# A change to a kernel

A Trainium2 kernel in Tile. Each change is traced through the code before it is run; then its result is given, and at the end why.

## The inputs

From the reference program:

~~~python
D_MODEL = 1024
BATCH = 1
SEQ = 2048
DEPTH = 1
CHUNK = 64
Q_BLOCK = 128
HEAD_DIM = 64
N_DIFF_HEADS = 4
DIFF_V_DIM = 2 * HEAD_DIM
N_SB_HEADS = 8
DIFF_WIDTH = N_DIFF_HEADS * DIFF_V_DIM
SB_WIDTH = N_SB_HEADS * HEAD_DIM
MIX_WIDTH = DIFF_WIDTH + SB_WIDTH
DIFF_QK_WIDTH = N_DIFF_HEADS * 2 * HEAD_DIM
IN_SPLITS = (DIFF_QK_WIDTH, 2 * DIFF_QK_WIDTH, 2 * DIFF_QK_WIDTH + DIFF_WIDTH,
             2 * DIFF_QK_WIDTH + DIFF_WIDTH + SB_WIDTH,
             2 * DIFF_QK_WIDTH + DIFF_WIDTH + 2 * SB_WIDTH)
IN_WIDTH = 2 * DIFF_QK_WIDTH + DIFF_WIDTH + 3 * SB_WIDTH
D_FF = 4 * D_MODEL
EPS = 1e-6
NEG_INF = -1e30
kernel_name = "hymba_diffattn_stickbreak_sqrelu_block"
_first_inputs = setup_inputs
_narrow_inputs = setup_inputs
_drawn_inputs = setup_inputs
def setup_inputs(seed: int = 0) -> dict:
    key = jax.random.key(seed)
    ks = jax.random.split(key, 16)
    f32 = jnp.float32
    def nrm(k, shape, scale):
        return jax.random.normal(k, shape, f32) * scale
    return {
        "x": nrm(ks[0], (BATCH, SEQ, D_MODEL), 1.0),
        "norm1_g": 1.0 + nrm(ks[1], (DEPTH, D_MODEL), 0.02),
        "w_in": nrm(ks[2], (DEPTH, D_MODEL, IN_WIDTH), D_MODEL ** -0.5),
        "lambda_q1": nrm(ks[3], (DEPTH, HEAD_DIM), 0.1),
        "lambda_k1": nrm(ks[4], (DEPTH, HEAD_DIM), 0.1),
        "lambda_q2": nrm(ks[5], (DEPTH, HEAD_DIM), 0.1),
        "lambda_k2": nrm(ks[6], (DEPTH, HEAD_DIM), 0.1),
        "diff_subln_g": 1.0 + nrm(ks[7], (DEPTH, DIFF_V_DIM), 0.02),
        "sb_norm_g": 1.0 + nrm(ks[8], (DEPTH, HEAD_DIM), 0.02),
        "w_out": nrm(ks[9], (DEPTH, MIX_WIDTH, D_MODEL), MIX_WIDTH ** -0.5),
        "norm2_g": 1.0 + nrm(ks[10], (DEPTH, D_MODEL), 0.02),
        "w_up": nrm(ks[11], (DEPTH, D_MODEL, D_FF), D_MODEL ** -0.5),
        "w_down": nrm(ks[12], (DEPTH, D_FF, D_MODEL), D_FF ** -0.5),
        "final_norm_g": 1.0 + nrm(ks[13], (D_MODEL,), 0.02),
    }
def setup_inputs(seed=0):
    import zlib
    import numpy as np
    out = dict(_first_inputs(seed))
    spreads = {}
    factors = {'lambda_q1': 4.432,
     'lambda_k1': 3.215,
     'lambda_q2': 8.0,
     'diff_subln_g': 5.95,
     'sb_norm_g': 5.28,
     'norm2_g': 3.766,
     'final_norm_g': 2.733}
    for name, (base, spread) in spreads.items():
        noise = np.random.default_rng([zlib.crc32(name.encode()), seed]).standard_normal(out[name].shape)
        drawn = base * np.exp(spread * noise) if base else spread * noise
        out[name] = __import__('jax').numpy.asarray(drawn.astype(out[name].dtype))
    for name, factor in factors.items():
        out[name] = (out[name] * factor).astype(out[name].dtype)
    return out
def setup_inputs(seed=0):
    out = dict(_narrow_inputs(seed))
    wider = {'lambda_q2': 12.0, 'diff_subln_g': 4.01, 'sb_norm_g': 4.01, 'final_norm_g': 3.07}
    for name, times in wider.items():
        mean = out[name].mean()
        out[name] = (mean + times * (out[name] - mean)).astype(out[name].dtype)
    return out
def setup_inputs(seed=0):
    import zlib
    import numpy as np
    out = dict(_drawn_inputs(seed))
    spreads = {}
    factors = {'lambda_q2': 8.0}
    for name, (base, spread) in spreads.items():
        noise = np.random.default_rng([zlib.crc32(name.encode()), seed]).standard_normal(out[name].shape)
        drawn = base * np.exp(spread * noise) if base else spread * noise
        out[name] = __import__('jax').numpy.asarray(drawn.astype(out[name].dtype))
    for name, factor in factors.items():
        out[name] = (out[name] * factor).astype(out[name].dtype)
    return out
~~~

## The kernel

This version passes the check below. Parts that the changes do not touch are left out, as marked.

~~~python
import math
from contextlib import ExitStack
import concourse.bass as bass
import concourse.tile as tile
from concourse import mybir
from concourse._compat import with_exitstack
from concourse.masks import make_identity
F32 = mybir.dt.float32
F32R = mybir.dt.float32r
BF16 = mybir.dt.bfloat16
AF = mybir.ActivationFunctionType
ALU = mybir.AluOpType
PSUM = bass.MemoryType.PSUM
DRAM = bass.MemoryType.DRAM
P = 128
S = 2048
D = 1024
DB = D // P
DFF = 4096
TW = 512
NT = S // TW
NG = 8
NDIFF = 4
NHEADS = 12
EPS = 1e-6
LAMBDA_INIT = 0.8 - 0.6 * math.exp(-0.0)
BIG = 1.0e30
FW = 2
HW = 1024
TLS = False
WLOOK = 2
SLOOK = 2
WRB = 3
WPB = 2
XSG = 5
VD = 4
VDEF = 4
BAL = 1
CW = 1024
RW = "tile"
LAG = 3
ATB = 4
KB = 4
VB = 5
PSS = 2
PST = 3
PSO = 1
PSP = 2
ROWB = 6
TMPB = 5
LA_D = 1
LA_S = 3
MARG = 0.3
DEL_D = 0.6
DEL_S = 0.1
ALR = 0
MSD = 24
def f32(ap):
    return ap.bitcast(F32)
@with_exitstack
def hybrid_block(ctx, tc, xT, n1g, w_in, lq1, lk1, lq2, lk2, subg, sbg, w_out, n2g, w_up, w_down, fg, outT):
    nc = tc.nc
    PE, V, A, G = nc.tensor, nc.vector, nc.scalar, nc.gpsimd
    const = ctx.enter_context(tc.tile_pool(name="const", bufs=1))
    dram = ctx.enter_context(tc.tile_pool(name="dram", bufs=1, space=DRAM))
    small = ctx.enter_context(tc.tile_pool(name="small", bufs=6))
    ident = const.tile([P, P], F32, name="ident")
    make_identity(nc, ident)
    identb = const.tile([P, P], BF16, name="identb")
    ones = const.tile([P, P], F32, name="ones")
    G.memset(ones, 1.0)
    sel = const.tile([P, 4], F32, name="sel")
    G.memset(sel, 0.0)
# ... lines 74 to 76 left out
    selr = const.tile([P, 4], F32R, name="selr")
    V.tensor_copy(selr, sel)
    def load_vec(src, name, shape):
        t = const.tile(shape, F32, name=name)
        nc.sync.dma_start(t, src)
        return t
    g1t = load_vec(n1g, "g1t", [P, DB])
    g2t = const.tile([P, DB], F32, name="g2t")
    gft = const.tile([P, DB], F32, name="gft")
    gain_d = const.tile([P, 1], F32, name="gain_d")
    gain_s = const.tile([P, 1], F32, name="gain_s")
    neg_lam = const.tile([P, 1], F32, name="neg_lam")
    def late_consts():
# ... lines 90 to 92 left out
        V.tensor_scalar(out=gain_d, in0=gain_d, scalar1=1.0 - LAMBDA_INIT, scalar2=None, op0=ALU.mult)
        nc.sync.dma_start(gain_s[0:64], sbg)
        nc.sync.dma_start(gain_s[64:128], sbg)
        le = const.tile([P, 2], F32, name="le")
        for n, (qv, kv_) in enumerate(((lq1, lk1), (lq2, lk2))):
            qt = small.tile([P, 64], F32, name="lqt", bufs=1)
            kt = small.tile([P, 64], F32, name="lkt", bufs=1)
# ... lines 100 to 103 left out
        A.activation(out=le, in_=le, func=AF.Exp)
        V.tensor_tensor(out=neg_lam, in0=le[:, 1:2], in1=le[:, 0:1], op=ALU.subtract)
        V.tensor_scalar(out=neg_lam, in0=neg_lam, scalar1=-LAMBDA_INIT, scalar2=None, op0=ALU.add)
    k_scr = [[dram.tile([P, 1024], F32, name=f"ks{t}_{g}") for g in range(NG)] for t in range(NT - 1)]
    v_scr = [[dram.tile([P, 1024], F32, name=f"vs{t}_{g}") for g in range(NG)] for t in range(NT - 1)]
    o_scr = [[dram.tile([P, TW], F32, name=f"os{t}_{g}") for g in range(NG)] for t in range(NT)]
    ms_scr = [dram.tile([NHEADS, TW], F32, name=f"ms{t}") for t in range(NT)]
    l_scr = [[dram.tile([TW], F32, name=f"ls{t}_{g}") for g in range(NDIFF)] for t in range(NT)]
    r_scr = [dram.tile([NHEADS, TW], F32, name=f"rs{t}") for t in range(NT)]
    h_scr = [[dram.tile([P, TW], F32, name=f"hs{t}_{d}") for d in range(DB)] for t in range(NT)]
    wrp = ctx.enter_context(tc.tile_pool(name="wrp", bufs=WRB))
    wp = ctx.enter_context(tc.tile_pool(name="wp", bufs=WPB))
    xp = ctx.enter_context(tc.tile_pool(name="xp", bufs=1))
    bcp = ctx.enter_context(tc.tile_pool(name="bcp", bufs=1))
    tpa = ctx.enter_context(tc.tile_pool(name="tpa", bufs=TMPB))
    ps_p = ctx.enter_context(tc.tile_pool(name="ps_p", bufs=PSP, space=PSUM))
    sqs0 = bcp.tile([P, TW], F32, name="sqs0")
    rb2 = []
    def rsqrt(v, n, p=P):
        s = small.tile([P, 64], F32, name="rs_s", bufs=1)[:p, :n]
        r = small.tile([P, 64], F32, name="rs_r", bufs=1)[:p, :n]
        t = small.tile([P, 64], F32, name="rs_t", bufs=1)[:p, :n]
        A.activation(out=s, in_=v, func=AF.Sqrt)
        V.reciprocal(out=r, in_=s)
        V.tensor_tensor(out=t, in0=r, in1=r, op=ALU.mult)
        V.tensor_tensor(out=t, in0=t, in1=v, op=ALU.mult)
        V.tensor_scalar(out=t, in0=t, scalar1=-0.5, scalar2=1.5, op0=ALU.mult, op1=ALU.add)
        V.tensor_tensor(out=r, in0=r, in1=t, op=ALU.mult)
        return r
    def rstd_rows(sq, out, dg, pool=None, tag="pp"):
        nb = TW // P
        pool = pool or ps_p
        ps = pool.tile([P, TW], F32, tag=tag, name="ps_sum")
        for b in range(nb):
            PE.matmul(ps[:, b:b + 1], lhsT=sq[:, b * P:(b + 1) * P], rhs=ones[:, 0:1], start=True, stop=True)
        v = small.tile([P, nb], F32, name="rs_v")
        V.tensor_scalar(out=v, in0=ps[:, 0:nb], scalar1=1.0 / D, scalar2=EPS, op0=ALU.mult, op1=ALU.add)
        r = rsqrt(v, nb)
        for b in range(nb):
            V.tensor_scalar(out=dg[:, b * P:(b + 1) * P], in0=ident, scalar1=r[:, b:b + 1], scalar2=None, op0=ALU.mult)
        yield
        ps2 = pool.tile([P, TW], F32, tag=tag, name="ps_bc")
        PE.matmul(ps2, lhsT=ones, rhs=dg, start=True, stop=True)
        A.copy(out, ps2)
    light = [A]
    def copy(out, in_):
        if light[0] is A:
            A.copy(out, in_)
        else:
            V.tensor_copy(out, in_)
    def subtract(out, in0, in1):
        (G if light[0] is A else V).tensor_tensor(out=out, in0=in0, in1=in1, op=ALU.subtract)
    def load_w(src, pool, tag, parts=1):
        wr = wrp.tile([P, D], F32, tag="wr", name="wr")
        if len(src.shape) == 3:
            src = src.rearrange("p a c -> p (a c)")
        n = D // parts
        for c in range(0, D, n):
            nc.sync.dma_start(wr[:, c:c + n], src[:, c:c + n])
        return wr, pool, tag, n
    def split_w(wr, pool, tag, n):
        wh = pool.tile([P, D], F32R, tag=tag + "h", name=tag + "h")
        wl = pool.tile([P, D], F32R, tag=tag + "l", name=tag + "l")
        for c in range(0, D, n):
            copy(wh[:, c:c + n], wr[:, c:c + n])
            G.tensor_tensor(out=wl[:, c:c + n], in0=wr[:, c:c + n], in1=f32(wh[:, c:c + n]), op=ALU.subtract)
        return wh, wl
    def cols(g):
        return (4 + g, g, 8 + g) if g < NDIFF else (12 + g, 8 + g, 16 + g)
    w_srcs = [w_in[c] for _ in range(NT) for g in range(NG) for c in cols(g)]
    w_srcs += [w_out[d] for _ in range(NT) for d in range(DB)]
    w_srcs += [w_up[f] for _ in range(S // HW) for f in range(DFF // P)]
    w_got, w_raw = [], []
    w_next = [0]
    def next_w():
        while len(w_raw) < WLOOK and w_next[0] < len(w_srcs):
            w_raw.append(load_w(w_srcs[w_next[0]], wp, "w"))
            w_next[0] += 1
        while len(w_got) < SLOOK and w_raw:
            w_got.append(split_w(*w_raw.pop(0)))
        return w_got.pop(0)
    def mm3(ps, w, cs, xh, xl, start, stop):
        wh, wl = w
        PE.matmul(ps, lhsT=wh[:, cs], rhs=xh, start=start, stop=False)
        PE.matmul(ps, lhsT=wh[:, cs], rhs=xl, start=False, stop=False)
        PE.matmul(ps, lhsT=wl[:, cs], rhs=xh, start=False, stop=stop)
    def blk(d):
        return slice(d * P, (d + 1) * P)
    later = []
    def defer(fn, steps):
        later.append([steps, fn])
    def tick():
        for it in list(later):
            it[0] -= 1
            if it[0] <= 0:
                later.remove(it)
                it[1]()
    def flush():
        while later:
            later.pop(0)[1]()
    def run_later(gen, steps):
        def go():
            if next(gen, 0) != 0:
                defer(go, steps)
        defer(go, steps)
    def out_proj(T, mixed, sqs):
        for g in range(NG):
            rb = tpa.tile([P, TW], F32, tag="tmp", name="rb")
            if g < NDIFF:
                nc.sync.dma_start(rb, r_scr[T][g:g + 1, :].to_broadcast([P, TW]))
            else:
                h0 = 4 + 2 * (g - 4)
                nc.sync.dma_start(rb[0:64], r_scr[T][h0:h0 + 1, :].to_broadcast([64, TW]))
                nc.sync.dma_start(rb[64:128], r_scr[T][h0 + 1:h0 + 2, :].to_broadcast([64, TW]))
            ot = tpa.tile([P, TW], F32, tag="tmp", name="om")
            nc.sync.dma_start(ot, o_scr[T][g])
            gain = gain_d if g < NDIFF else gain_s
            V.scalar_tensor_tensor(out=ot, in0=ot, scalar=gain[:, 0:1], in1=rb, op0=ALU.mult, op1=ALU.mult)
            mh, ml = mixed(g)
            A.copy(mh, ot)
            V.tensor_tensor(out=ml, in0=ot, in1=f32(mh), op=ALU.subtract)
            if g == 0:
                ms = []
            ms.append((mh, ml))
            yield
        for d in range(DB):
            w = next_w()
            xr = tpa.tile([P, TW], F32, tag="tmp", name="xr")
            nc.sync.dma_start(xr, xT[blk(d), T * TW:(T + 1) * TW])
            ps = ps_p.tile([P, TW], F32, tag="pp", name="ps_h")
            for g in range(NG):
                mm3(ps, w, blk(g), ms[g][0], ms[g][1], g == 0, g == NG - 1)
                yield
            V.tensor_tensor(out=xr, in0=ps, in1=xr, op=ALU.add)
            nc.sync.dma_start(h_scr[T][d], xr)
            if d == 0:
                A.activation(out=sqs, in_=xr, func=AF.Square)
            else:
                sq = tpa.tile([P, TW], F32, tag="tmp", name="sq")
                A.activation(out=sq, in_=xr, func=AF.Square)
                V.tensor_tensor(out=sqs, in0=sqs, in1=sq, op=ALU.add)
        yield
        if T > 0:
            run_later(rstd_rows(sqs, rb2[T], tpa.tile([P, TW], F32, tag="tmp", name="dg")), 3)
    def head_stats(T):
        v = small.tile([96, 64], F32, name="msv", bufs=1)
        l = small.tile([96, 64], F32, name="msl", bufs=1)
        G.memset(l, 1.0)
        nc.sync.dma_start(v, ms_scr[T].rearrange("h (b t) -> (h b) t", t=64))
        for g in range(NDIFF):
            nc.sync.dma_start(l[8 * g:8 * g + 8], l_scr[T][g].rearrange("(b t) -> b t", t=64))
        V.tensor_tensor(out=l, in0=l, in1=l, op=ALU.mult)
        V.scalar_tensor_tensor(out=v, in0=l, scalar=EPS, in1=v, op0=ALU.mult, op1=ALU.add)
        r = rsqrt(v, 64, 96)
        nc.sync.dma_start(r_scr[T].rearrange("h (b t) -> (h b) t", t=64), r)
    def xtiles(n):
        return (xp.tile([P, TW], F32R, tag=f"xh{n}", name=f"xh{n}"),
                xp.tile([P, TW], F32R, tag=f"xl{n}", name=f"xl{n}"))
    with ExitStack() as pa:
        acon = pa.enter_context(tc.tile_pool(name="acon", bufs=1))
        qp = pa.enter_context(tc.tile_pool(name="qp", bufs=2))
        kp = pa.enter_context(tc.tile_pool(name="kp", bufs=KB))
        vp = pa.enter_context(tc.tile_pool(name="vp", bufs=VB))
        rowp = pa.enter_context(tc.tile_pool(name="rowp", bufs=ROWB))
        atp = pa.enter_context(tc.tile_pool(name="atp", bufs=ATB))
        ap_ = pa.enter_context(tc.tile_pool(name="ap", bufs=2))
        ps_s = pa.enter_context(tc.tile_pool(name="ps_s", bufs=PSS, space=PSUM))
        ps_t = pa.enter_context(tc.tile_pool(name="ps_t", bufs=PST, space=PSUM))
        ps_o = pa.enter_context(tc.tile_pool(name="ps_o", bufs=PSO, space=PSUM))
        base = acon.tile([P, S], F32, name="base")
        maskb = acon.tile([P, P], BF16, name="maskb")
        G.iota(base, pattern=[[-1, S]], base=S - P, channel_multiplier=1, allow_small_or_imprecise_dtypes=True)
        def attention_consts():
            V.tensor_copy(identb, ident)
            A.activation(out=base, in_=base, func=AF.Abs)
            G.memset(base[0:64, S - 64:S], BIG)
            G.memset(maskb, 0.0)
            G.affine_select(out=maskb, in_=maskb, compare_op=ALU.is_gt, fill=-BIG, base=0, pattern=[[-1, P]],
                            channel_multiplier=1)
        rbx, xs = {}, {}
        q2t, qlt, kt, vt = {}, {}, {}, {}
        def x_stats(T, tiles=None):
            rbx[T] = ap_.tile([P, TW], F32, tag="rbx", name="rbx")
            sqs = sqs0
            for d in range(DB):
                if tiles is None:
                    raw = tpa.tile([P, TW], F32, tag="tmp", name="xraw")
                    nc.sync.dma_start(raw, xT[blk(d), T * TW:(T + 1) * TW])
                else:
                    raw = tiles[d]
                sq = sqs if d == 0 else tpa.tile([P, TW], F32, tag="tmp", name="sq")
                if tiles is not None and d % 2 == 0:
                    G.tensor_tensor(out=sq, in0=raw, in1=raw, op=ALU.mult)
                else:
                    A.activation(out=sq, in_=raw, func=AF.Square)
                if d > 0:
                    V.tensor_tensor(out=sqs, in0=sqs, in1=sq, op=ALU.add)
                yield
            yield from rstd_rows(sqs, rbx[T], tpa.tile([P, TW], F32, tag="tmp", name="dg"), ps_t, "pt")
        first_stats = []
        v_left = {}
        def load_x(T):
            raws = {}
            rows = [rowp.tile([P, 2064], F32, tag="row", name="xrow") for _ in range(2)] if T == 0 else None
            stats = x_stats(0, raws) if T == 0 else None
            for d in range(DB):
                if T == 0:
                    raw = raws[d] = rows[d // 4][:, (d % 4) * TW:(d % 4 + 1) * TW]
                else:
                    raw = tpa.tile([P, TW], F32, tag="tmp", name="xraw")
                nc.sync.dma_start(raw, xT[blk(d), T * TW:(T + 1) * TW])
                h, lo = xs[d] = xtiles(d)
                A.activation(out=h, in_=raw, func=AF.Copy, scale=g1t[:, d:d + 1])
                V.scalar_tensor_tensor(out=lo, in0=raw, scalar=g1t[:, d:d + 1], in1=f32(h), op0=ALU.mult, op1=ALU.subtract)
                if T == 0:
                    next(stats)
            if T == 0:
                first_stats.append(stats)
        def project(T, g):
            diff = g < NDIFF
# ... lines 324 to 330 left out
            kk = kp.tile([P, 1024], F32R, tag="k", name="k")
            vv = vp.tile([P, 1024], F32R, tag="v", name="v")
            kt[T, g, T], vt[T, g, T] = kk, vv
            for t in (range(T) if diff else range(T - 1, -1, -1)):
                for tt, pool, scr, nm in ((kt, kp, k_scr, "k"), (vt, vp, v_scr, "v")):
                    k2 = pool.tile([P, 1024], F32R, tag=nm, name=nm)
                    nc.sync.dma_start(f32(k2), scr[t][g])
                    tt[T, g, t] = k2
            q2 = qp.tile([P, 2, TW], F32R, tag="q2", name="q2")
            ql = qp.tile([P, TW], F32R, tag="ql", name="ql")
# ... lines 341 to 359 left out
            for n in range(3):
# ... lines 361 to 364 left out
                ps = ps_p.tile([P, TW], F32, tag="pp", name="ps_proj")
# ... lines 366 to 385 left out
        def values_of(T, g):
            fn = v_left.pop((T, g), None)
            if fn is not None:
                fn()
        def scaled(T, ps, by):
            tmp = tpa.tile([P, TW], F32, tag="tmp", name="pj")
            if by == 1.0:
                V.tensor_tensor(out=tmp, in0=ps, in1=rbx[T], op=ALU.mult)
            else:
                V.scalar_tensor_tensor(out=tmp, in0=ps, scalar=by, in1=rbx[T], op0=ALU.mult, op1=ALU.mult)
            return tmp
        def transpose_v(T, g, vv, vf):
            pt = ps_t.tile([P, TW], F32, tag="pt", name="ps_vt")
# ... lines 399 to 412 left out
        def scores(T, g, m, qb, c, n, diag):
            kv = kt[T, g, c]
            q2, ql = q2t[T, g], qlt[T, g]
            ps = ps_s.tile([P, TW], F32, tag="ps", name="ps_sc")
            r = slice(64 * m, 64 * m + 64)
            PE.matmul(ps[:, :n], lhsT=q2[:, m, blk(qb)], rhs=kv[:, m * TW:m * TW + n], start=True, stop=False)
            PE.matmul(ps[:, :n], lhsT=ql[r, blk(qb)], rhs=kv[r, m * TW:m * TW + n], start=False, stop=not diag)
            if diag:
                PE.matmul(ps[:, n - P:n], lhsT=identb, rhs=maskb, start=False, stop=True)
            return ps
        todo = []
        def weigh(T, g, po, kbs, getter, diff, m, last_kb, first, last, done):
            values_of(T, g)
            for n0 in range(0, len(kbs), 2):
                part = kbs[n0:n0 + 2]
                pt = ps_t.tile([P, TW], F32, tag="pt", name="ps_at")
# ... lines 429 to 435 left out
                ah = atp.tile([P, TW], F32R, tag="ah", name="ah")
                al = atp.tile([P, TW], F32R, tag="al", name="al")
# ... lines 438 to 467 left out
        def finish(T, g, j, ot):
            tok = j * 256
            nc.sync.dma_start(o_scr[T][g][:, tok:tok + 256], ot)
            sq = ap_.tile([P, 256], F32, tag="osq", name="osq", bufs=1)
            sh = ap_.tile([P, 256], F32R, tag="osh", name="osh", bufs=1)
            sl = ap_.tile([P, 256], F32R, tag="osl", name="osl", bufs=1)
# ... lines 474 to 477 left out
            def sums():
                ps = ps_p.tile([P, TW], F32, tag="pp", name="ps_ms")
                PE.matmul(ps[0:2, 0:256], lhsT=s2, rhs=sh, start=True, stop=False)
                PE.matmul(ps[0:2, 0:256], lhsT=s2, rhs=sl, start=False, stop=True)
                ms = ap_.tile([P, 256], F32, tag="osq", name="ms", bufs=1)
                V.tensor_copy(ms[0:nh], ps[0:nh, 0:256])
                nc.sync.dma_start(ms_scr[T][h0:h0 + nh, tok:tok + 256], ms[0:nh])
                if g == NG - 1 and j == 1:
                    head_stats(T)
            defer(sums, MSD)
        def next_po():
            return ps_o.tile([P, 2 * P], F32, tag="po", name="po")
        def diff_stages(T, g):
            slope = 2.0 ** (-2 * (g + 1))
            lsum = []
            def stage(j):
                atts = []
                def scores_of():
                    if j == 0:
                        lsum.append(small.tile([P, TW // P], F32, tag="lsum", name="lsum", bufs=2))
                    for qq in range(2):
# ... lines 499 to 501 left out
                        mn = small.tile([P, 2, NT], F32, tag="mn", name="mn")
                        l = small.tile([P, 1], F32, tag="l", name="l")
                        rows = []
                        order = [T] + list(range(T))
                        for m in range(2):
                            row = rowp.tile([P, 2064], F32, tag="row", name="row")
# ... lines 508 to 519 left out
                        r = small.tile([P, 1], F32, tag="r", name="r")
                        V.reciprocal(out=r, in_=l)
                        c2 = small.tile([P, 1], F32, tag="c2", name="c2")
# ... lines 523 to 531 left out
                def weigh_of():
                    last_kb = 4 * T + 2 * j + 1
                    mine = {}
                    def done():
                        ot = ap_.tile([P, 2 * P], F32, tag="ot", name="ot")
                        A.copy(ot, mine["po"])
                        finish(T, g, j, ot)
                    yield from weigh(T, g, mine, list(range(last_kb + 1)), lambda qq, kb: atts[qq][:, blk(kb)],
                                     True, 0, last_kb, True, True, done)
# ... lines 541 to 543 left out
        def sb_stages(T, g):
            out = []
            state = {}
            def stage(j, m, c):
                last_kb = 4 * T + 2 * j + 1
                mine = {}
                def scores_of():
                    row = rowp.tile([P, 2064], F32, tag="row", name="row")
# ... lines 552 to 571 left out
                def weigh_of():
                    tv = mine["tv"]
                    hi_kb = last_kb if c == T else 4 * c + 3
                    def done():
                        if c > 0:
                            return
                        if m == 0:
                            state["ot"] = ap_.tile([P, 2 * P], F32, tag="ot", name="ot")
                        po, ot = state[j, m, "po"]["po"], state["ot"]
                        tmp = ap_.tile([P, 2 * P], F32, tag="osq", name="otmp", bufs=1)
# ... lines 582 to 591 left out
        units = [(T, g) for T in range(NT) for g in range(NG)]
        stages = []
        for u, (T, g) in enumerate(units):
# ... lines 595 to 617 left out
        cum = [0.0]
        for x in steps:
            cum.append(cum[-1] + x[2])
        fills = [project(T, g) for T, g in units]
        fills.append(out_proj(0, xtiles, sqs0))
        start = [cum[first_S[u]] for u in range(len(units))] + [cum[-1]]
        for _ in fills[0]:
            pass
        fu = 1
        done_f = 0.0
        gens = {}
        NF = 27.0
        for e, (k, is_s, _) in enumerate(steps):
            u = stages[k][0]
            if is_s and first_S[u] == e:
                while fu <= u:
                    for _ in fills[fu]:
                        tick()
                    fu += 1
                    done_f = 0.0
            light[0] = A if stages[k][1] or not BAL else V
            if (k, is_s) not in gens:
                gens[k, is_s] = stages[k][2 if is_s else 3]()
            next(gens[k, is_s], 0)
            tick()
            if fu < len(fills):
                a0, a1 = start[fu - 1], start[fu] * (1 - MARG) + start[fu - 1] * MARG
                want = NF * (cum[e + 1] - a0) / max(1e-6, a1 - a0)
                while fu < len(fills) and done_f < want:
                    if next(fills[fu], 0) == 0:
                        fu += 1
                        done_f = 0.0
                        break
                    tick()
                    done_f += 1.0
            last_of = e + 1 == len(steps) or not any(x[0] == k and x[1] == is_s for x in steps[e + 1:e + 60])
            if last_of:
                for _ in gens[k, is_s]:
                    tick()
        light[0] = A
        while todo:
            todo.pop(0)()
        flush()
        for f in fills[fu:]:
            for _ in f:
                tick()
        flush()
    with ExitStack() as pb:
        hp = pb.enter_context(tc.tile_pool(name="hp", bufs=1, reuse_waits=RW))
        rb2 += [hp.tile([P, TW], F32, name=f"rb2_{t}") for t in range(NT)]
        NH = S // HW
        NTH = HW // TW
        NCH = DFF // (FW * P)
        ps_d = pb.enter_context(tc.tile_pool(name="ps_d", bufs=4, space=PSUM))
        def hp_tiles(n):
            return (hp.tile([P, TW], F32R, tag=f"hh{n}", name=f"hh{n}"),
                    hp.tile([P, TW], F32R, tag=f"hl{n}", name=f"hl{n}"))
        def prep(H, t, out):
            for d in range(DB):
                raw = tpa.tile([P, TW], F32, tag="tmp", name="hraw")
                nc.sync.dma_start(raw, h_scr[H * NTH + t][d])
                h, lo = (hp_tiles if t == 0 else xtiles)(d)
                A.activation(out=h, in_=raw, func=AF.Copy, scale=g2t[:, d:d + 1])
                V.scalar_tensor_tensor(out=lo, in0=raw, scalar=g2t[:, d:d + 1], in1=f32(h), op0=ALU.mult, op1=ALU.subtract)
                out[t, d] = h, lo
                yield
        hs = {}
        with ExitStack() as pm:
            mp = pm.enter_context(tc.tile_pool(name="mp", bufs=1, reuse_waits=RW))
            def mtiles(g):
                return (mp.tile([P, TW], F32R, tag=f"mh{g}", name="mh"),
                        mp.tile([P, TW], F32R, tag=f"ml{g}", name="ml"))
            run_later(rstd_rows(sqs0, rb2[0], tpa.tile([P, TW], F32, tag="tmp", name="dg")), 3)
            gens = [out_proj(T, mtiles if T % 2 else xtiles, mp.tile([P, TW], F32, tag="sqs", name="sqs", bufs=2)) for T in range(1, NT)]
            for _ in range(NG):
                next(gens[0])
            for n, gen in enumerate(gens):
                if n + 1 < len(gens):
                    for k, _ in enumerate(gen):
                        tick()
                        if k >= 12 and k % 6 == 0 and k < 12 + 6 * NG:
                            next(gens[n + 1])
                else:
                    side = prep(0, 0, hs)
                    for _ in gen:
                        tick()
                        next(side, 0)
                    for _ in side:
                        pass
            flush()
        bp = pb.enter_context(tc.tile_pool(name="bp", bufs=2, reuse_waits=RW))
        accs = {}
        def load_acc(H):
            for t in range(NTH):
                for d in range(DB):
                    a = hp.tile([P, TW], F32, tag=f"acc{t}_{d}", name="acc")
                    nc.sync.dma_start(a, h_scr[H * NTH + t][d])
                    accs[H, t, d] = a
        def final(H, t):
            T = H * NTH + t
            sqs = bp.tile([P, TW], F32, tag="fs", name="sqs")
            for d in range(DB):
                a = accs[H, t, d]
                if d == 0:
                    A.activation(out=sqs, in_=a, func=AF.Square)
                else:
                    sq = tpa.tile([P, TW], F32, tag="tmp", name="sq")
                    A.activation(out=sq, in_=a, func=AF.Square)
                    V.tensor_tensor(out=sqs, in0=sqs, in1=sq, op=ALU.add)
                yield
            rb3 = bp.tile([P, TW], F32, tag="rb3", name="rb3", bufs=1)
            yield
            yield from rstd_rows(sqs, rb3, tpa.tile([P, TW], F32, tag="tmp", name="dg"))
            for d in range(DB):
                a = accs[H, t, d]
                V.scalar_tensor_tensor(out=a, in0=a, scalar=gft[:, d:d + 1], in1=rb3, op0=ALU.mult, op1=ALU.mult)
                nc.sync.dma_start(outT[blk(d), T * TW:(T + 1) * TW], a)
                yield
        def chain(*gens):
            for g in gens:
                yield from g
        def down_w(c):
            return [split_w(*load_w(w_down[blk(c * FW + f), :], bp, "d")) for f in range(FW)]
        def up(H, us):
            for f in range(FW):
                w = next_w()
                for t in range(NTH):
                    ps = ps_p.tile([P, TW], F32, tag="pp", name="ps_u")
                    for d in range(DB):
                        mm3(ps, w, blk(d), hs[t, d][0], hs[t, d][1], d == 0, d == DB - 1)
                    u = tpa.tile([P, TW], F32, tag="tmp", name="u")
                    V.scalar_tensor_tensor(out=u, in0=ps, scalar=0.0, in1=rb2[H * NTH + t], op0=ALU.max, op1=ALU.mult)
                    G.tensor_tensor(out=u, in0=u, in1=u, op=ALU.mult)
                    uh = bp.tile([P, TW], F32R, tag="uh", name="uh", bufs=6)
                    ul = bp.tile([P, TW], F32R, tag="ul", name="ul", bufs=6)
                    A.copy(uh, u)
                    V.tensor_tensor(out=ul, in0=u, in1=f32(uh), op=ALU.subtract)
                    us[t, f] = (uh, ul)
                    yield
        def down(H, ws, us):
            for t in range(NTH):
                for d in range(DB):
                    ps = ps_d.tile([P, TW], F32, tag="pd", name="ps_d")
                    for f in range(FW):
                        mm3(ps, ws[f], blk(d), us[t, f][0], us[t, f][1], f == 0, f == FW - 1)
                    a = accs[H, t, d]
                    V.tensor_tensor(out=a, in0=ps, in1=a, op=ALU.add)
                    yield
        side = chain(prep(0, 1, hs))
        for _ in side:
            pass
        for H in range(NH):
            for c in range(NCH):
                us = {}
                wd = down_w(c)
                if c == 0:
                    load_acc(H)
                for _ in up(H, us):
                    for _ in range(10 if c == 0 else 2):
                        next(side, 0)
                    tick()
                if c + 1 == NCH and H + 1 < NH:
                    for _ in side:
                        pass
                    side = chain(prep(H + 1, 0, hs), prep(H + 1, 1, hs))
                if c + 1 < NCH:
                    for _ in down(H, wd, us):
                        next(side, 0)
                        tick()
                else:
                    fin = [final(H, t) for t in range(NTH)]
                    for n, _ in enumerate(down(H, wd, us)):
                        next(side, 0)
                        next(fin[n // DB])
                        if n >= DB:
                            next(fin[0], 0)
                        tick()
                    for _ in side:
                        pass
                    side = chain(*fin)
        for _ in side:
            pass
        flush()
def kernel(x, norm1_g, w_in, lambda_q1, lambda_k1, lambda_q2, lambda_k2, diff_subln_g, sb_norm_g, w_out,
           norm2_g, w_up, w_down, final_norm_g):
    import numpy as np
    import concourse.bacc as bacc
    from concourse.bass_utils import run_bass_kernel_spmd
    def c(a):
        return np.ascontiguousarray(a)
    def blocks(w):
        return c(w.reshape(DB, P, -1, P).transpose(2, 1, 0, 3))
    ins = {
        "xT": c(np.asarray(x)[0].T),
        "n1g": c(np.asarray(norm1_g).reshape(DB, P).T),
        "w_in": blocks(np.asarray(w_in)[0]),
        "lq1": c(np.asarray(lambda_q1).reshape(1, 64)),
        "lk1": c(np.asarray(lambda_k1).reshape(1, 64)),
        "lq2": c(np.asarray(lambda_q2).reshape(1, 64)),
        "lk2": c(np.asarray(lambda_k2).reshape(1, 64)),
        "subg": c(np.asarray(diff_subln_g).reshape(P, 1)),
        "sbg": c(np.asarray(sb_norm_g).reshape(64, 1)),
        "w_out": blocks(np.asarray(w_out)[0]),
        "n2g": c(np.asarray(norm2_g).reshape(DB, P).T),
        "w_up": blocks(np.asarray(w_up)[0]),
        "w_down": c(np.asarray(w_down)[0]),
        "fg": c(np.asarray(final_norm_g).reshape(DB, P).T),
    }
    nc = bacc.Bacc("TRN2", target_bir_lowering=False, num_devices=1)
    args = [nc.dram_tensor(f"in_{n}", a.shape, mybir.dt.from_np(a.dtype), kind="ExternalInput").ap() for n, a in ins.items()]
    args.append(nc.dram_tensor("outT", (D, S), F32, kind="ExternalOutput").ap())
    with tile.TileContext(nc, schedule_with_timeline_sim=TLS) as tc:
        hybrid_block(tc, *args)
    r = run_bass_kernel_spmd(nc, [{f"in_{n}": a for n, a in ins.items()}], core_ids=[0])
    return c(r.results[0]["outT"].T)[None]
~~~

## The check

Each version is built for the chip and then run in the instruction-level simulator with its race detector on. The run must end, and the outputs must be finite and agree with the reference within bounds. A version can fail by a data race, a semaphore race, a deadlock, NaN or inf, wrong values, a read of memory that it has not written, or a refusal by the build. The simulator fills memory that was never written with NaN and refuses most reads of bytes that still belong to an earlier tile. Tile gives a tile its slot at its first write; tiles of one tag take their slots in the order in which the code first writes them, while other ready work may be reordered; a deadlock over slots is found when the kernel is built.

## Change 1, to the kernel above

~~~diff
--- before.py
+++ after.py
@@ -55,6 +55,17 @@
 DEL_S = 0.1
 ALR = 0
 MSD = 24
+STD = 12
+MXS = 5
+MX0 = 6
+TDR = 5
+TDF = 12
+NFO = 10.0
+FW1 = 8
+TSP = 2
+V3 = 2
+P1S = 4
+PPU = 2
 def f32(ap):
     return ap.bitcast(F32)
 @with_exitstack
@@ -130,8 +141,8 @@
         V.tensor_scalar(out=t, in0=t, scalar1=-0.5, scalar2=1.5, op0=ALU.mult, op1=ALU.add)
         V.tensor_tensor(out=r, in0=r, in1=t, op=ALU.mult)
         return r
-    def rstd_rows(sq, out, dg, pool=None, tag="pp"):
-        nb = TW // P
+    def rstd_rows(sq, out, pool=None, tag="pp"):
+        nb = out.shape[-1] // P
         pool = pool or ps_p
         ps = pool.tile([P, TW], F32, tag=tag, name="ps_sum")
         for b in range(nb):
@@ -139,12 +150,14 @@
         v = small.tile([P, nb], F32, name="rs_v")
         V.tensor_scalar(out=v, in0=ps[:, 0:nb], scalar1=1.0 / D, scalar2=EPS, op0=ALU.mult, op1=ALU.add)
         r = rsqrt(v, nb)
+        dg = tpa.tile([P, TW], F32, tag="tmp", name="dg")
         for b in range(nb):
             V.tensor_scalar(out=dg[:, b * P:(b + 1) * P], in0=ident, scalar1=r[:, b:b + 1], scalar2=None, op0=ALU.mult)
         yield
         ps2 = pool.tile([P, TW], F32, tag=tag, name="ps_bc")
-        PE.matmul(ps2, lhsT=ones, rhs=dg, start=True, stop=True)
-        A.copy(out, ps2)
+        n = nb * P
+        PE.matmul(ps2[:, :n], lhsT=ones, rhs=dg[:, :n], start=True, stop=True)
+        A.copy(out, ps2[:, :n])
     light = [A]
     def copy(out, in_):
         if light[0] is A:
@@ -175,12 +188,14 @@
     w_srcs += [w_up[f] for _ in range(S // HW) for f in range(DFF // P)]
     w_got, w_raw = [], []
     w_next = [0]
-    def next_w():
+    def fill_w():
         while len(w_raw) < WLOOK and w_next[0] < len(w_srcs):
             w_raw.append(load_w(w_srcs[w_next[0]], wp, "w"))
             w_next[0] += 1
         while len(w_got) < SLOOK and w_raw:
             w_got.append(split_w(*w_raw.pop(0)))
+    def next_w():
+        fill_w()
         return w_got.pop(0)
     def mm3(ps, w, cs, xh, xl, start, stop):
         wh, wl = w
@@ -242,9 +257,7 @@
                 sq = tpa.tile([P, TW], F32, tag="tmp", name="sq")
                 A.activation(out=sq, in_=xr, func=AF.Square)
                 V.tensor_tensor(out=sqs, in0=sqs, in1=sq, op=ALU.add)
-        yield
-        if T > 0:
-            run_later(rstd_rows(sqs, rb2[T], tpa.tile([P, TW], F32, tag="tmp", name="dg")), 3)
+        run_later(rstd_rows(sqs, rb2[T]), STD)
     def head_stats(T):
         v = small.tile([96, 64], F32, name="msv", bufs=1)
         l = small.tile([96, 64], F32, name="msl", bufs=1)
@@ -299,7 +312,7 @@
                 if d > 0:
                     V.tensor_tensor(out=sqs, in0=sqs, in1=sq, op=ALU.add)
                 yield
-            yield from rstd_rows(sqs, rbx[T], tpa.tile([P, TW], F32, tag="tmp", name="dg"), ps_t, "pt")
+            yield from rstd_rows(sqs, rbx[T], ps_t, "pt")
         first_stats = []
         v_left = {}
         def load_x(T):
@@ -642,7 +655,7 @@
             tick()
             if fu < len(fills):
                 a0, a1 = start[fu - 1], start[fu] * (1 - MARG) + start[fu - 1] * MARG
-                want = NF * (cum[e + 1] - a0) / max(1e-6, a1 - a0)
+                want = (NF if fu < len(units) else NFO) * (cum[e + 1] - a0) / max(1e-6, a1 - a0)
                 while fu < len(fills) and done_f < want:
                     if next(fills[fu], 0) == 0:
                         fu += 1
@@ -655,12 +668,15 @@
                 for _ in gens[k, is_s]:
                     tick()
         light[0] = A
+        rest = fills[fu]
         while todo:
             todo.pop(0)()
-        flush()
-        for f in fills[fu:]:
-            for _ in f:
+            for _ in range(TDR):
+                next(rest)
                 tick()
+        for _ in range(TDF):
+            next(rest)
+            tick()
         flush()
     with ExitStack() as pb:
         hp = pb.enter_context(tc.tile_pool(name="hp", bufs=1, reuse_waits=RW))
@@ -687,115 +703,137 @@
             def mtiles(g):
                 return (mp.tile([P, TW], F32R, tag=f"mh{g}", name="mh"),
                         mp.tile([P, TW], F32R, tag=f"ml{g}", name="ml"))
-            run_later(rstd_rows(sqs0, rb2[0], tpa.tile([P, TW], F32, tag="tmp", name="dg")), 3)
-            gens = [out_proj(T, mtiles if T % 2 else xtiles, mp.tile([P, TW], F32, tag="sqs", name="sqs", bufs=2)) for T in range(1, NT)]
-            for _ in range(NG):
-                next(gens[0])
+            gens = [rest] + [out_proj(T, mtiles if T % 2 else xtiles, mp.tile([P, TW], F32, tag="sqs", name="sqs", bufs=2)) for T in range(1, NT)]
+            sides = gens[1:] + [prep(0, 0, hs)]
             for n, gen in enumerate(gens):
-                if n + 1 < len(gens):
-                    for k, _ in enumerate(gen):
-                        tick()
-                        if k >= 12 and k % 6 == 0 and k < 12 + 6 * NG:
-                            next(gens[n + 1])
-                else:
-                    side = prep(0, 0, hs)
-                    for _ in gen:
-                        tick()
-                        next(side, 0)
-                    for _ in side:
-                        pass
-            flush()
+                mixed = 0
+                for k, _ in enumerate(gen):
+                    tick()
+                    if k >= (MX0 if n else 0) and k % (MXS if n else 3) == 0 and mixed < NG:
+                        next(sides[n])
+                        mixed += 1
+                while mixed < NG:
+                    next(sides[n])
+                    mixed += 1
         bp = pb.enter_context(tc.tile_pool(name="bp", bufs=2, reuse_waits=RW))
         accs = {}
-        def load_acc(H):
-            for t in range(NTH):
-                for d in range(DB):
-                    a = hp.tile([P, TW], F32, tag=f"acc{t}_{d}", name="acc")
-                    nc.sync.dma_start(a, h_scr[H * NTH + t][d])
-                    accs[H, t, d] = a
-        def final(H, t):
+        def load_acc(H, t, d):
+            accs[H, t, d] = hp.tile([P, TW], F32, tag=f"acc{t}_{d}", name="acc")
+            nc.sync.dma_start(accs[H, t, d], h_scr[H * NTH + t][d])
+        def final(H, t, c0=0, n=TW, wait=3):
             T = H * NTH + t
+            cs = slice(c0, c0 + n)
+            last = H + 1 == NH and t + 1 == NTH
             sqs = bp.tile([P, TW], F32, tag="fs", name="sqs")
             for d in range(DB):
-                a = accs[H, t, d]
+                a = accs[H, t, d][:, cs]
                 if d == 0:
-                    A.activation(out=sqs, in_=a, func=AF.Square)
+                    A.activation(out=sqs[:, :n], in_=a, func=AF.Square)
                 else:
                     sq = tpa.tile([P, TW], F32, tag="tmp", name="sq")
-                    A.activation(out=sq, in_=a, func=AF.Square)
-                    V.tensor_tensor(out=sqs, in0=sqs, in1=sq, op=ALU.add)
+                    A.activation(out=sq[:, :n], in_=a, func=AF.Square)
+                    (V if last else G).tensor_tensor(out=sqs[:, :n], in0=sqs[:, :n], in1=sq[:, :n], op=ALU.add)
+                if H + 1 == NH:
+                    A.activation(out=a, in_=a, func=AF.Copy, scale=gft[:, d:d + 1])
                 yield
-            rb3 = bp.tile([P, TW], F32, tag="rb3", name="rb3", bufs=1)
-            yield
-            yield from rstd_rows(sqs, rb3, tpa.tile([P, TW], F32, tag="tmp", name="dg"))
+            rb3 = bp.tile([P, TW], F32, tag="rb3", name="rb3", bufs=3)
+            for _ in range(wait):
+                yield
+            for _ in rstd_rows(sqs, rb3[:, :n]):
+                for _ in range(3):
+                    yield
             for d in range(DB):
-                a = accs[H, t, d]
-                V.scalar_tensor_tensor(out=a, in0=a, scalar=gft[:, d:d + 1], in1=rb3, op0=ALU.mult, op1=ALU.mult)
-                nc.sync.dma_start(outT[blk(d), T * TW:(T + 1) * TW], a)
+                a = accs[H, t, d][:, cs]
+                end = last and c0 + n == TW
+                if H + 1 < NH:
+                    V.scalar_tensor_tensor(out=a, in0=a, scalar=gft[:, d:d + 1], in1=rb3, op0=ALU.mult, op1=ALU.mult)
+                else:
+                    (V if d % 3 < V3 else G).tensor_tensor(out=a, in0=a, in1=rb3[:, :n], op=ALU.mult)
+                (nc.scalar if end and d % 2 else nc.sync).dma_start(outT[blk(d), T * TW + c0:T * TW + c0 + n], a)
+                if H + 1 < NH:
+                    load_acc(H + 1, t, d)
                 yield
         def chain(*gens):
             for g in gens:
                 yield from g
         def down_w(c):
             return [split_w(*load_w(w_down[blk(c * FW + f), :], bp, "d")) for f in range(FW)]
-        def up(H, us):
-            for f in range(FW):
-                w = next_w()
-                for t in range(NTH):
-                    ps = ps_p.tile([P, TW], F32, tag="pp", name="ps_u")
+        def up(H, us, by_tile):
+            if by_tile:
+                w0 = next_w()
+                ws = [w0, w_got.pop(0)]
+                order = [(f, t) for t in range(NTH) for f in range(FW)]
+            else:
+                ws = []
+                order = [(f, t) for f in range(FW) for t in range(NTH)]
+            for f, t in order:
+                if f == len(ws):
+                    ws.append(next_w())
+                w = ws[f]
+                ps = ps_p.tile([P, TW], F32, tag="pp", name="ps_u")
+                for d in range(DB):
+                    mm3(ps, w, blk(d), hs[t, d][0], hs[t, d][1], d == 0, d == DB - 1)
+                    yield
+                u = tpa.tile([P, TW], F32, tag="tmp", name="u")
+                V.scalar_tensor_tensor(out=u, in0=ps, scalar=0.0, in1=rb2[H * NTH + t], op0=ALU.max, op1=ALU.mult)
+                G.tensor_tensor(out=u, in0=u, in1=u, op=ALU.mult)
+                uh = bp.tile([P, TW], F32R, tag="uh", name="uh", bufs=6)
+                ul = bp.tile([P, TW], F32R, tag="ul", name="ul", bufs=6)
+                A.copy(uh, u)
+                V.tensor_tensor(out=ul, in0=u, in1=f32(uh), op=ALU.subtract)
+                us[t, f] = (uh, ul)
+            fill_w()
+        def down(H, ws, us, parts=(1,) * NTH):
+            for t in range(NTH):
+                n = TW // parts[t]
+                for cs in (slice(c, c + n) for c in range(0, TW, n)):
                     for d in range(DB):
-                        mm3(ps, w, blk(d), hs[t, d][0], hs[t, d][1], d == 0, d == DB - 1)
-                    u = tpa.tile([P, TW], F32, tag="tmp", name="u")
-                    V.scalar_tensor_tensor(out=u, in0=ps, scalar=0.0, in1=rb2[H * NTH + t], op0=ALU.max, op1=ALU.mult)
-                    G.tensor_tensor(out=u, in0=u, in1=u, op=ALU.mult)
-                    uh = bp.tile([P, TW], F32R, tag="uh", name="uh", bufs=6)
-                    ul = bp.tile([P, TW], F32R, tag="ul", name="ul", bufs=6)
-                    A.copy(uh, u)
-                    V.tensor_tensor(out=ul, in0=u, in1=f32(uh), op=ALU.subtract)
-                    us[t, f] = (uh, ul)
-                    yield
-        def down(H, ws, us):
-            for t in range(NTH):
-                for d in range(DB):
-                    ps = ps_d.tile([P, TW], F32, tag="pd", name="ps_d")
-                    for f in range(FW):
-                        mm3(ps, ws[f], blk(d), us[t, f][0], us[t, f][1], f == 0, f == FW - 1)
-                    a = accs[H, t, d]
-                    V.tensor_tensor(out=a, in0=ps, in1=a, op=ALU.add)
-                    yield
-        side = chain(prep(0, 1, hs))
-        for _ in side:
-            pass
+                        ps = ps_d.tile([P, TW], F32, tag="pd", name="ps_d")
+                        for f in range(FW):
+                            mm3(ps[:, cs], ws[f], blk(d), us[t, f][0][:, cs], us[t, f][1][:, cs], f == 0, f == FW - 1)
+                        a = accs[H, t, d][:, cs]
+                        V.tensor_tensor(out=a, in0=ps[:, cs], in1=a, op=ALU.add)
+                        yield
+        side = prep(0, 1, hs)
+        fins = iter(())
+        for t in range(NTH):
+            for d in range(DB):
+                load_acc(0, t, d)
         for H in range(NH):
             for c in range(NCH):
                 us = {}
                 wd = down_w(c)
-                if c == 0:
-                    load_acc(H)
-                for _ in up(H, us):
-                    for _ in range(10 if c == 0 else 2):
-                        next(side, 0)
+                end = c + 1 == NCH
+                for n, _ in enumerate(up(H, us, c == 0 or end)):
+                    if end and n == 16 and H + 1 < NH:
+                        side = prep(H + 1, 0, hs)
+                    if next(side, 0) == 0:
+                        next(fins, 0)
                     tick()
-                if c + 1 == NCH and H + 1 < NH:
-                    for _ in side:
-                        pass
-                    side = chain(prep(H + 1, 0, hs), prep(H + 1, 1, hs))
-                if c + 1 < NCH:
+                for _ in side:
+                    pass
+                if not end:
                     for _ in down(H, wd, us):
-                        next(side, 0)
+                        next(fins, 0)
                         tick()
                 else:
-                    fin = [final(H, t) for t in range(NTH)]
-                    for n, _ in enumerate(down(H, wd, us)):
-                        next(side, 0)
+                    if H + 1 < NH:
+                        side = prep(H + 1, 1, hs)
+                        parts = (1,) * NTH
+                        fin = [final(H, t, wait=FW1 if t else 3) for t in range(NTH)]
+                    else:
+                        parts = (1,) * (NTH - 1) + (TSP,)
+                        fin = [final(H, t) for t in range(NTH - 1)]
+                        fin += [final(H, NTH - 1, q * TW // TSP, TW // TSP) for q in range(TSP)]
+                    for n, _ in enumerate(down(H, wd, us, parts)):
+                        if n >= P1S:
+                            next(side, 0)
+                        for f in fin[:n // DB]:
+                            next(f, 0)
                         next(fin[n // DB])
-                        if n >= DB:
-                            next(fin[0], 0)
                         tick()
-                    for _ in side:
-                        pass
-                    side = chain(*fin)
-        for _ in side:
+                    fins = chain(*fin)
+        for _ in fins:
             pass
         flush()
 def kernel(x, norm1_g, w_in, lambda_q1, lambda_k1, lambda_q2, lambda_k2, diff_subln_g, sb_norm_g, w_out,
~~~

### Trace

1. The hunks in order.
- New constants: `STD`, `MXS`, `MX0`, `TDR`, `TDF`, `NFO`, `FW1`, `TSP`, `V3`, `P1S`, `PPU`.
- `rstd_rows` takes its width from `out` and allocates `dg` itself from `tpa` tag `tmp`.
- `next_w` is split into `fill_w` plus a pop (`wrp`, `wp`).
- `out_proj` loses its last `yield` and defers `rstd_rows(sqs, rb2[T])` by `STD` for every T.
- The x statistics follow the new signature.
- The last fill is paced by `NFO`; `rest = fills[fu]` is stepped during the drain and finished in phase b.
- The `pm` block has a new mixing loop over four generators; its `flush()` is gone.
- `load_acc` works per tile; `final` handles column parts, scales in place and reloads accumulators; `rb3` goes from 1 to 3 buffers.
- `up` gets a tile order and a yield per d; `down` gets column parts; the H/c loop has new side work.

2. Can `rest = fills[fu]` or a bare `next(rest)` run off the end? The line `while fu <= u` leaves `fu` at 32 or more after the last unit, and fill 32 is `out_proj(0, ...)`. It yields 8 + 64 = 72 times. Pacing asks for at most about 10/0.7 = 15, and the final drain for 12. That leaves room for 9 entries of `todo` at 5 each; with `LAG = 3` about 3 are expected. The queue is filled in left-out lines of `weigh`, so the exact count is not visible. Nothing printed breaks it.

3. Does `rest` use closed storage in phase b? Its tiles come from outer pools, among them `xp`, `tpa`, `wrp`, `wp`, `ps_p` and, for `sqs0`, `bcp`. It reaches `rb2[T]` only at its end, after `rb2 +=` has run. Head statistics of T=3 are traced by the `flush()` before `pa` closes, so `r_scr[3]` is written before `out_proj(3)` reads it.

4. Do the mixed operand tiles collide? T=0 and T=2 use `xtiles`, T=1 and T=3 use `mtiles`. T=2's first phase runs inside trip n=1, after T=0's matmuls are traced; T=3's runs inside n=2, after T=1's. `prep(0, 0)` uses `hp_tiles`. Each side needs 8 steps, and `while mixed < NG` supplies any missing ones.

5. `dg` now lives across 12 ticks. For T=0 in trip n=1 it is written at k=11 and read at k=23. Between them `tmp` gets rb, om, sq, xr, rb, om. If the second rb had to take the slot of `dg`, would the broadcast matmul depend on it? The matmul needs the `pp` bank of d=1, freed by a VectorE add traced before that rb. PE reaches it without the new rb, so no cycle forms.

6. Now the deferred work of T=3. `sqs` for T=1 to 3 is `mp.tile(... tag="sqs", bufs=2)`. T=1's statistics run in trip n=2 before the first write of T=3's `sqs`, and T=2's run in n=3. T=3's generator ends trip n=3 by calling `run_later(rstd_rows(sqs, rb2[T]), STD)`, which stores a count of 12. The `for` loop then ends with no further tick. `mixed` is already 8 (k = 10, 15, ..., 45), so nothing else runs. The removed `flush()` was the only line draining `later` before `pm` closes.

7. What happens to those bytes? `mp` closes with `PE.matmul(ps[:, b:b + 1], lhsT=sq[...])` for T=3 not yet traced. Then `bp` opens. `mp` held 16 × 2 + 2 × 2 = 36 KiB per partition; `bp` takes 16 for `dh`/`dl`, 24 for `uh`/`ul`, 4 for `fs` and 6 for `rb3`, 50 KiB, opened right after `mp` closes. Before the twelfth tick, `down_w(0)` writes both `dh` and both `dl` tiles, and the first `uh`/`ul` follow the eighth yield. Only at the twelfth tick of `up(0)` does the matmul read the old `sqs`. If closing `mp` frees its bytes, the read finds another tile's data. `rb2[3]`, consumed only at H=1, t=1, would come from it.

8. Can a wait save it? `reuse_waits=RW` orders new tiles after users of old ones, but this user is traced after the new writes. If releases gather every accessor, late ones included, the write into `bp` would be held back instead. The code does not settle which holds.

9. The MLP weights. In a tile-order `up`, `next_w` fills `w_got` to 2 and pops one, so `w_got.pop(0)` has its element. `fill_w` at the end rewrites `wp` slots whose readers are all traced. Raw weights held across `down_w` number at most one of the 3 `wr` slots.

10. `prep(H + 1, 0, hs)` starts at n=16. Tile order makes n=0 to 15 the t=0 groups, so replacing `hs[0, d]` comes after its last reader. `prep(0, 1, hs)` finishes at n=7, before t=1 starts at n=16. `prep(1, 1, hs)` starts in `down`, when no `up` reader is left.

11. Are the H=1 accumulators present before `down(1, ...)`? The end loop advances the first `final` by 16 of 22 yields and the second by 8 of 27. About 25 remain and `up` at c=0 offers 32 steps; side work is already exhausted. Every `load_acc(1, t, d)` is traced in time.

12. In the last chunk `down` yields 8 + 16 = 24 times and `fin` has 3 entries, so `fin[n // DB]` stays in range. Half-column groups use `ps[:, cs]`, each alone in its bank; the Trainium skill's PSUM page states that a first matmul clears bits over the whole bank, which harms nothing with one open group. GpSimd gets only SBUF operands, as that page requires. `rb3` adds 4 KiB; the printed phase-b pools total near 200 KiB of about 208.

13. The weighed forecast: the rest closes, and the late `sqs` read of step 6 stands out. Most likely it meets bytes now owned by `bp` tiles. A refusal at build, or a release that waits for the late reader and so a pass, remain possible.

Verdict before the run: it reads memory that it has not written, or goes out of bounds (chance of passing: 36 in 100).

### Result

The version passed the check.

## Why change 1 passed

A near version was refused by the build:

~~~text
ValueError: I-27724: Engine Pool is invalid for TensorScalarPtr instruction. Must be DVE. A scalar_tensor_tensor runs only on the Vector engine (DVE), and the compiler refuses the program. Use nc.vector.scalar_tensor_tensor
  line 863, in kernel: hybrid_block(tc, *args)
  line 827, in hybrid_block: next(f, 0)
  line 746, in final: eng.scalar_tensor_tensor(out=a, in0=a, scalar=gft[:, d:d + 1], in1=rb3[:, :n], op0=ALU.mult, op1=ALU.mult)
~~~

From that version to this one:

~~~diff
--- before.py
+++ after.py
@@ -62,6 +62,7 @@
 TDF = 12
 NFO = 10.0
-FW1 = 14
+FW1 = 8
 TSP = 2
+V3 = 2
 P1S = 4
 PPU = 2
@@ -732,7 +733,9 @@
                     sq = tpa.tile([P, TW], F32, tag="tmp", name="sq")
                     A.activation(out=sq[:, :n], in_=a, func=AF.Square)
-                    (V if H + 1 == NH else G).tensor_tensor(out=sqs[:, :n], in0=sqs[:, :n], in1=sq[:, :n], op=ALU.add)
+                    (V if last else G).tensor_tensor(out=sqs[:, :n], in0=sqs[:, :n], in1=sq[:, :n], op=ALU.add)
+                if H + 1 == NH:
+                    A.activation(out=a, in_=a, func=AF.Copy, scale=gft[:, d:d + 1])
                 yield
-            rb3 = bp.tile([P, TW], F32, tag="rb3", name="rb3", bufs=1)
+            rb3 = bp.tile([P, TW], F32, tag="rb3", name="rb3", bufs=3)
             for _ in range(wait):
                 yield
@@ -743,6 +746,8 @@
                 a = accs[H, t, d][:, cs]
                 end = last and c0 + n == TW
-                eng = G if H + 1 == NH and (not end or d % 2) else V
-                eng.scalar_tensor_tensor(out=a, in0=a, scalar=gft[:, d:d + 1], in1=rb3[:, :n], op0=ALU.mult, op1=ALU.mult)
+                if H + 1 < NH:
+                    V.scalar_tensor_tensor(out=a, in0=a, scalar=gft[:, d:d + 1], in1=rb3, op0=ALU.mult, op1=ALU.mult)
+                else:
+                    (V if d % 3 < V3 else G).tensor_tensor(out=a, in0=a, in1=rb3[:, :n], op=ALU.mult)
                 (nc.scalar if end and d % 2 else nc.sync).dma_start(outT[blk(d), T * TW + c0:T * TW + c0 + n], a)
                 if H + 1 < NH:
~~~

The near version chose `eng = G if H + 1 == NH and (not end or d % 2) else V` and then called `eng.scalar_tensor_tensor`. Its message says "Engine Pool is invalid for TensorScalarPtr instruction. Must be DVE". That rule comes from the message.

This version removes the Pool form. For H=0 the call is always `V.scalar_tensor_tensor`. For H=1 the gain is applied by `A.activation(out=a, in_=a, func=AF.Copy, scale=gft[:, d:d + 1])`. What remains is the two-tensor product `(V if d % 3 < V3 else G).tensor_tensor`, an ordinary GpSimd operation on SBUF operands.

The in-place scaling is sound. `AF.Square` reads `a` in an earlier statement, so the statistics use the unscaled sum. Each step of `final` follows the `down` add for that d and those columns, and the parts are disjoint.

The other delicate place is T=3's deferred `rstd_rows`, which reads `sqs` after `mp` has closed. The run met no foreign bytes there. The likely reason is that a tile's release is built from all recorded accessors, the late matmul included, so reuse waits. The near run does not test this.

On a chip. No chip run of this version is shown, and a pass in the simulator leaves that open.

The trace in hindsight. Step 13 went wrong: of the two cases that steps 7 and 8 had left open, it took the wrong one as the most likely. The count was right: `run_later(rstd_rows(sqs, rb2[T]), STD)` leaves 12 ticks, and none comes before `mp` closes. The false step was treating the pool's exit as freeing the bytes at that point. Instructions are recorded first and scheduled on leaving `TileContext`, and a release depends on every accessor, so a read traced late most likely still holds the slot.

Step 8 named that alternative and then said "The code does not settle which holds"; the builder's documented release rule favours it. The question left was a slot cycle. For the PSUM side, `ps_sum` takes the `pp` bank freed by the first group's `V.scalar_tensor_tensor`, which needs `rb2[0]` and the `u` tile from `tpa`, and nothing from `bp`.

Step 12 checked GpSimd only for SBUF operands, not which instruction it receives. That check is what the near version failed.

To carry over. When work is deferred past a pool's close, take the slot's release from all recorded accessors and look for a cycle, rather than assuming the close frees the bytes. When work moves to GpSimd, check that the engine accepts that instruction, as well as where its operands lie.
